# Two-layer modulated transformer encoder with three attention branches and gated FFN

A Trainium2 kernel in Tile, and a series of changes to it. Each change is traced through the code, then its result is given.

The kernel cuts the whole network into a list of weight items, each of which loads up to 256 rows of a weight matrix by DMA. Most items split their weights into a rounded part and a remainder on ScalarE and VectorE, so that three TensorE products accumulate in PSUM. Token half 0 of an item runs in its own iteration and token half 1 runs `LAG` iterations later, except for the first eight items and where `pend` is emptied at a flush or at the end of the list, and `later` postpones transposes by a fixed number of steps. Attention and most modulation work is attached to item indices through `side` and runs before the matmuls of that iteration. Tile adds the semaphores from the order in which the code accesses each tile, and each tag shares a fixed number of slots.

## The inputs

The reference program's inputs, by name, type and shape:

~~~text
x: float32 [1, 256, 1024]
c: float32 [1, 1024]
ada_w: float32 [2, 1024, 6144]
ada_b: float32 [2, 6144]
norm_mix_g: float32 [2, 1024]
norm_ffn_g: float32 [2, 1024]
w_in: float32 [2, 1024, 5024]
na_rpb: float32 [2, 4, 15, 31]
mla_q_norm_g: float32 [2, 256]
mla_kv_norm_g: float32 [2, 128]
mla_w_uq: float32 [2, 256, 384]
mla_w_ukv: float32 [2, 128, 512]
gqa_q_norm_g: float32 [2, 64]
gqa_k_norm_g: float32 [2, 64]
w_br_na: float32 [2, 256, 1024]
w_br_mla: float32 [2, 256, 1024]
w_br_gqa: float32 [2, 512, 1024]
w_out: float32 [2, 1024, 1024]
ffn_w_gate_up: float32 [2, 1024, 5632]
ffn_w_down: float32 [2, 2816, 1024]
final_norm_g: float32 [1024]
~~~

## The kernel

This version passes the check below.

~~~python
from contextlib import ExitStack
import numpy as np
import concourse.bass as bass
import concourse.tile as tile
from concourse import mybir
from concourse._compat import with_exitstack
F32 = mybir.dt.float32
F32R = mybir.dt.float32r
AF = mybir.ActivationFunctionType
ALU = mybir.AluOpType
AX = mybir.AxisListType
P = 128
L = 2
S = 256
D = 1024
NT = S // P
KC = D // P
W = 64
EPS = 1e-6
NEG = -3.0e38
FF = 2816
FFC = FF // P
LAG = 4
DC = 9
DEF = 8
DH = 10
DM = 4
SD = 2
DG = 4
DN = 4
@with_exitstack
def encoder_kernel(ctx: ExitStack, tc: tile.TileContext, x, consts, cols, rows, ada_b, rpb, ada_w, w_in,
                   w_uq, w_ukv, w_na, w_mla, w_gqa, w_out, w_gu, w_dn, fng, out):
    nc = tc.nc
    cpool = ctx.enter_context(tc.tile_pool(name="cpool", bufs=1))
    act = ctx.enter_context(tc.tile_pool(name="act", bufs=2))
    rawp = ctx.enter_context(tc.tile_pool(name="rawp", bufs=5))
    spl = ctx.enter_context(tc.tile_pool(name="spl", bufs=7))
    s4p = ctx.enter_context(tc.tile_pool(name="s4p", bufs=12))
    s2p = ctx.enter_context(tc.tile_pool(name="s2p", bufs=2))
    tmp = ctx.enter_context(tc.tile_pool(name="tmp", bufs=6))
    ppl = ctx.enter_context(tc.tile_pool(name="ppl", bufs=6))
    modp = ctx.enter_context(tc.tile_pool(name="modp", bufs=2))
    smp = ctx.enter_context(tc.tile_pool(name="smp", bufs=4))
    psmm = ctx.enter_context(tc.tile_pool(name="psmm", bufs=4, space=bass.MemoryType.PSUM))
    pstp = ctx.enter_context(tc.tile_pool(name="pstp", bufs=3, space=bass.MemoryType.PSUM))
    pso = ctx.enter_context(tc.tile_pool(name="pso", bufs=1, space=bass.MemoryType.PSUM))
    uid = [0]
    def nm(s):
        uid[0] += 1
        return f"{s}_{uid[0]}"
    def t4(shape, dtype=F32):
        return s4p.tile(shape, dtype, tag="s4", name=nm("s4"))
    def t2(shape, dtype=F32):
        return tmp.tile(shape, dtype, tag="tm", name=nm("tm"))
    def sm(n):
        return smp.tile([P, n], F32, tag=f"sm{n}", name=nm("sm"))
    def tpb():
        return pstp.tile([P, 512], F32, tag="tp", name=nm("tp"))
    x_sb = cpool.tile([P, NT, D], F32, name="x_sb")
    NCOL = cols.shape[1]
    cols_sb = cpool.tile([P, NCOL], F32, name="cols_sb")
    nc.sync.dma_start(cols_sb, cols)
    NCON = consts.shape[1]
    con = cpool.tile([P, NCON], F32, name="con")
    nc.sync.dma_start(con, consts)
    o = 0
    axC = con[:, o:o + 128].rearrange("p (t d) -> p t d", t=NT); o += 128
    axS = con[:, o:o + 128].rearrange("p (t d) -> p t d", t=NT); o += 128
    mlC = con[:, o:o + 64].rearrange("p (t d) -> p t d", t=NT); o += 64
    mlS = con[:, o:o + 64].rearrange("p (t d) -> p t d", t=NT); o += 64
    mask = con[:, o:o + 64]; o += 64
    ident = con[:, o:o + P]; o += P
    ones = cpool.tile([P, 1], F32, name="ones")
    nc.vector.memset(ones, 1.0)
    ones1 = cpool.tile([P, 2], F32R, name="ones1")
    nc.vector.tensor_copy(ones1, ones.to_broadcast([P, 2]))
    onesr = ones1[:, 0:1].to_broadcast([P, P])
    nhalf = cpool.tile([P, 8], F32, name="nhalf")
    nc.vector.memset(nhalf, -0.5)
    sc = cpool.tile([P, KC], F32, name="sc")
    nc.scalar.activation(sc, cols_sb[:, 0:KC], AF.Silu)
    def colp(l, kind, j0, n):
        base = KC + l * 64 + {"b": 0, "gm": 48, "gf": 56}[kind]
        return cols_sb[:, base + j0: base + j0 + n]
    def rstd_of(ms, n):
        r = sm(n)
        nc.gpsimd.tensor_tensor(out=r, in0=ms, in1=nhalf[:, 0:n], op=ALU.pow)
        return r
    mods = {}
    def col_mod(l, m, j0, n, acc):
        if (l, m) not in mods:
            mods[(l, m)] = modp.tile([P, KC], F32, tag=f"c{m}", name=nm("cm"))
        dst = mods[(l, m)][:, j0:j0 + n]
        ps = tpb()
        pv = ps.rearrange("p (j q) -> p j q", j=4)
        for j in range(n):
            nc.tensor.transpose(pv[:, j, :], acc[:, j * P:(j + 1) * P], ident)
        red = sm(4)[:, 0:n]
        nc.vector.tensor_reduce(out=red, in_=pv[:, 0:n, :], op=ALU.add, axis=AX.X)
        bcol = colp(l, "b", m * KC + j0, n)
        if m in (1, 4):
            r2 = sm(4)[:, 0:n]
            nc.vector.tensor_tensor(out=r2, in0=red, in1=bcol, op=ALU.add)
            g = colp(l, "gm" if m == 1 else "gf", j0, n)
            nc.vector.scalar_tensor_tensor(out=dst, in0=r2, scalar=1.0, in1=g, op0=ALU.add, op1=ALU.mult)
        else:
            nc.vector.tensor_tensor(out=dst, in0=red, in1=bcol, op=ALU.add)
    def ada_acc(acc, raw, kc0, nk):
        for j in range(nk):
            kc = kc0 + j
            if kc == 0:
                nc.vector.tensor_scalar_mul(acc, raw[:, j, :], sc[:, 0:1])
            else:
                nc.vector.scalar_tensor_tensor(out=acc, in0=raw[:, j, :], scalar=sc[:, kc:kc + 1], in1=acc,
                                               op0=ALU.mult, op1=ALU.add)
    def ada_quarter_load(l, m, q, u):
        c0 = m * D + q * 256
        raw = t4([P, 4, 256])
        nc.sync.dma_start(raw, ada_w[l, u * 512:(u + 1) * 512, c0:c0 + 256].rearrange("(k p) n -> p k n", p=P))
        return raw
    def ada_quarter_dve(l, ms, q, raws):
        accs = {m: modp.tile([P, 512], F32, tag="acc", name=nm("acc"))[:, 0:256] for m in ms}
        for kc in range(KC):
            for m in ms:
                ada_acc(accs[m], raws[(m, kc // 4)][:, kc % 4:kc % 4 + 1, :], kc, 1)
        for m in ms:
            col_mod(l, m, q * 2, 2, accs[m])
    def ada_quarter_pe(l, m, q, raws):
        if (l, m) not in mods:
            mods[(l, m)] = modp.tile([P, KC], F32, tag=f"c{m}", name=nm("cm"))
        ps = tpb()
        for kc in range(KC):
            nc.tensor.matmul(ps[0:1, 0:256], sc[:, kc:kc + 1], raws[(m, kc // 4)][:, kc % 4, :], start=(kc == 0),
                             stop=(kc == KC - 1))
        row = t2([1, 256])
        nc.scalar.copy(row, ps[0:1, 0:256])
        pc = tpb()
        for j in range(2):
            nc.tensor.matmul(pc[:, j:j + 1], row[0:1, j * P:(j + 1) * P], ones[0:1, 0:1], start=True, stop=True)
        nc.vector.tensor_tensor(out=mods[(l, m)][:, q * 2:q * 2 + 2], in0=pc[:, 0:2],
                                in1=colp(l, "b", m * KC + q * 2, 2), op=ALU.add)
    def ada_units(l, m, hf, row):
        st = {}
        def unit(u):
            def go():
                if u == 0:
                    st["acc"] = modp.tile([P, 512], F32, tag="acc", name=nm("acc"))
                raw = rawp.tile([P, 2, 512], F32, tag="raw", name=nm("raw"))
                c0 = m * D + hf * 512
                nc.sync.dma_start(raw, ada_w[l, u * 256:(u + 1) * 256, c0:c0 + 512].rearrange("(k p) n -> p k n", p=P))
                ada_acc(st["acc"], raw, 2 * u, 2)
                if u == 3:
                    fin()
            return go
        def fin():
            acc = st["acc"]
            if not row:
                later(DG, lambda: col_mod(l, m, hf * 4, 4, acc))
                return
            if hf == 0:
                mods[(l, m)] = modp.tile([P, D], F32, tag="G", name=nm("G"), bufs=1)
            bb = t2([P, 512])
            c0 = m * D + hf * 512
            nc.sync.dma_start(bb, ada_b[l, c0:c0 + 512].partition_broadcast(P))
            ah, al = t2([P, 512], F32R), t2([P, 512], F32R)
            split_to(ah, al, acc)
            def b_():
                ps = tpb()
                nc.tensor.matmul(ps, onesr, ah, start=True, stop=False)
                nc.tensor.matmul(ps, onesr, al, start=False, stop=True)
                nc.vector.tensor_tensor(out=mods[(l, m)][:, hf * 512:(hf + 1) * 512], in0=ps, in1=bb, op=ALU.add)
            later(DG, b_)
        return [unit(u) for u in range(4)]
    def act_tiles():
        return (act.tile([P, KC, S], F32R, tag="hi", name=nm("hi")),
                act.tile([P, KC, S], F32R, tag="lo", name=nm("lo")))
    def split_to(hi_ap, lo_ap, src):
        nc.scalar.copy(hi_ap, src)
        nc.vector.tensor_tensor(out=lo_ap, in0=src, in1=hi_ap.bitcast(F32), op=ALU.subtract)
    def sumsq(t, hf, ss):
        junk = t2([P, 512])
        nc.scalar.activation(junk, x_sb[:, t, hf * 512:(hf + 1) * 512], AF.Square, scale=1.0 / 32.0,
                             accum_out=ss[:, hf:hf + 1])
    def x_rstd(t, ss):
        ms = sm(1)
        nc.gpsimd.tensor_scalar(out=ms, in0=ss[:, 0:1], scalar1=ss[:, 1:2], scalar2=EPS, op0=ALU.add, op1=ALU.add)
        return rstd_of(ms, 1)
    def x_scaled(t, r, hf):
        xs = t2([P, 512])
        nc.vector.tensor_scalar_mul(xs, x_sb[:, t, hf * 512:(hf + 1) * 512], r)
        return xs
    def transposed(xs):
        ps = tpb()
        pv = ps.rearrange("p (j q) -> p j q", j=4)
        for j in range(4):
            nc.tensor.transpose(pv[:, j, :], xs[:, j * P:(j + 1) * P], ident)
        return pv
    def modulate(t, kc0, n, xT, A, B, hT):
        full = t2([P, 512])
        fv = full.rearrange("p (j q) -> p j q", j=4)
        for j in range(n + 1):
            if j < n:
                kc = kc0 + j
                nc.scalar.activation(fv[:, j, :], xT[:, j, :], AF.Identity, scale=A[:, kc:kc + 1], bias=B[:, kc:kc + 1])
            if j >= 1:
                kc = kc0 + j - 1
                split_to(hT[0][:, kc, t * P:(t + 1) * P], hT[1][:, kc, t * P:(t + 1) * P], fv[:, j - 1, :])
    def norm(t, ss, A, B, hT):
        r = x_rstd(t, ss)
        xs = [x_scaled(t, r, hf) for hf in range(2)]
        def b_():
            for hf in range(2):
                modulate(t, hf * 4, 4, transposed(xs[hf]), A, B, hT)
        later(DN, b_)
    items = []
    state = {}
    def add(srcs, nk, n, mm, post=None, pre=()):
        items.append(dict(srcs=srcs, nk=nk, n=n, mm=mm, post=post, pre=list(pre)))
        return items[-1]
    def load_split(it):
        nk, n = it["nk"], it["n"]
        raw = rawp.tile([P, 2, 512], F32, tag="raw", name=nm("raw"))
        c = 0
        for src in it["srcs"]:
            w = src.shape[1]
            nc.sync.dma_start(raw[:, 0:nk, c:c + w], src.rearrange("(k p) n -> p k n", p=P))
            c += w
        if it.get("native"):
            it["w"] = raw
            return
        hi = spl.tile([P, 2, 512], F32R, tag="whi", name=nm("whi"))
        lo = spl.tile([P, 2, 512], F32R, tag="wlo", name=nm("wlo"))
        split_to(hi[:, 0:nk, 0:n], lo[:, 0:nk, 0:n], raw[:, 0:nk, 0:n])
        it["w"] = (hi, lo)
    def group(units_src, nkc, n, lhs, post, kc0=0, pres=None):
        ps = {}
        nu = (nkc + 1) // 2
        for u in range(nu):
            nk = min(2, nkc - 2 * u)
            def mm(t, it, u=u, nk=nk):
                if u == 0:
                    ps[t] = psmm.tile([P, 512], F32, tag="mm", name=nm("mm"))
                if it.get("native"):
                    for j in range(nk):
                        kc = 2 * u + j
                        nc.tensor.matmul(ps[t][:, 0:n], state["hF"][kc // 4][:, kc % 4, t * P:(t + 1) * P],
                                         it["w"][:, j, 0:n], start=(kc == 0), stop=(kc == nkc - 1))
                    return
                hi, lo = it["w"]
                for j in range(nk):
                    kc = 2 * u + j
                    first, last = kc == 0, kc == nkc - 1
                    nc.tensor.matmul(ps[t][:, 0:n], lhs(t, 0, kc), hi[:, j, 0:n], start=first, stop=False)
                    nc.tensor.matmul(ps[t][:, 0:n], lhs(t, 0, kc), lo[:, j, 0:n], start=False, stop=False)
                    nc.tensor.matmul(ps[t][:, 0:n], lhs(t, 1, kc), hi[:, j, 0:n], start=False, stop=last)
            pf = None
            if u == nu - 1:
                pf = lambda t: post(t, ps[t])
            add(units_src(u), nk, n, mm, pf)
    def lhs_of(T, off=0):
        return lambda t, part, kc: T[part][:, off + kc, t * P:(t + 1) * P]
    def kslice(w2d, c0, n):
        return lambda u: [w2d[u * 256:(u + 1) * 256, c0:c0 + n]]
    side = {}
    flush = set()
    cur = [0]
    deferred = []
    def later(k, fn):
        deferred.append((cur[0] + k, fn))
    def run_due(now):
        due = [f for d, f in deferred if d <= now]
        deferred[:] = [(d, f) for d, f in deferred if d > now]
        for f in due:
            f()
    def at(i, fn):
        side.setdefault(i, []).append(fn)
    ssn = {}
    def new_ss(key):
        ssn[key] = {t: smp.tile([P, 2], F32, tag="ss", name=nm("ss")) for t in range(NT)}
        return ssn[key]
    def layer(l):
        st = state.setdefault(l, {})
        if "hT" not in st:
            st["hT"] = None
        i0 = len(items)
        def params():
            rw = cpool.tile([P, 384], F32, tag="rw", name=nm("rw"))
            nc.sync.dma_start(rw, rows[l, 0:384].partition_broadcast(P))
            st["rw"] = rw
            gg = t2([P, 128])
            nc.sync.dma_start(gg, rows[l, 384:512].partition_broadcast(P))
            for nme, g0 in (("q", 0), ("k", 64)):
                gC = cpool.tile([P, NT, 64], F32, tag=f"gC{nme}", name=nm("gC"))
                gS = cpool.tile([P, NT, 64], F32, tag=f"gS{nme}", name=nm("gS"))
                g = gg[:, g0:g0 + 64]
                nc.gpsimd.tensor_tensor(out=gC, in0=axC, in1=g.unsqueeze(1).to_broadcast([P, NT, 64]), op=ALU.mult)
                gSv = gS.rearrange("p t (a b i) -> p t a b i", a=2, b=2)
                axv = axS.rearrange("p t (a b i) -> p t a b i", a=2, b=2)
                gv = g.rearrange("p (a b i) -> p a b i", a=2, b=2)
                for t in range(NT):
                    for b in range(2):
                        nc.gpsimd.tensor_tensor(out=gSv[:, t, :, b, :], in0=axv[:, t, :, b, :], in1=gv[:, :, 1 - b, :],
                                                op=ALU.mult)
                st["gC" + nme], st["gS" + nme] = gC, gS
            st["kpe"] = cpool.tile([P, NT, 32], F32, tag="kpe", name=nm("kpe"))
            st["rq"] = cpool.tile([P, NT, 8], F32, tag="rq", name=nm("rq"))
        def na_bias():
            st["bias"] = []
            for t in range(NT):
                hk = t4([P, 16, W])
                for r in range(2):
                    base = rpb[l, 2 * t + r]
                    src = bass.AP(tensor=base.tensor, offset=base.offset, ap=[[1, W], [127, 16], [1, W]])
                    nc.sync.dma_start(hk[r * W:(r + 1) * W], src)
                b = t4([P, 16, W])
                rev = bass.AP(tensor=hk.tensor, offset=hk.offset + W - 1, ap=[list(hk.ap[0]), [W, 16], [-1, W]])
                for h in range(4):
                    nc.gpsimd.tensor_tensor(out=b[:, 4 * h:4 * h + 4, :], in0=rev[:, 4 * h:4 * h + 4, :],
                                            in1=mask.unsqueeze(1).to_broadcast([P, 4, W]), op=ALU.add)
                st["bias"].append(b)
        def lazy(key, shape):
            if key not in st:
                st[key] = t4(shape)
            return st[key]
        win = w_in[l]
        def post_g1(t, ps):
            c = t2([P, 416])
            nc.scalar.copy(c, ps[:, 0:416])
            junk = t2([P, 512])
            s = sm(2)
            nc.scalar.activation(junk[:, 0:256], c[:, 0:256], AF.Square, scale=1.0 / 16.0, accum_out=s[:, 0:1])
            nc.scalar.activation(junk[:, 256:384], c[:, 256:384], AF.Square, scale=float(128.0 ** -0.5),
                                 accum_out=s[:, 1:2])
            ms = sm(2)
            nc.vector.tensor_scalar_add(ms, s, EPS)
            r = rstd_of(ms, 2)
            rw = st["rw"]
            cn = t2([P, 384])
            nc.vector.scalar_tensor_tensor(out=cn[:, 0:256], in0=c[:, 0:256], scalar=r[:, 0:1], in1=rw[:, 0:256],
                                           op0=ALU.mult, op1=ALU.mult)
            nc.vector.scalar_tensor_tensor(out=cn[:, 256:384], in0=c[:, 256:384], scalar=r[:, 1:2], in1=rw[:, 256:384],
                                           op0=ALU.mult, op1=ALU.mult)
            def b_():
                tpt = tpb()
                tv = tpt.rearrange("p (j q) -> p j q", j=4)
                for j in range(3):
                    nc.tensor.transpose(tv[:, j, :], cn[:, j * P:(j + 1) * P], ident)
                cT = t4([P, 2, 3, P], F32R)
                st.setdefault("cT", {})[t] = cT
                split_to(cT[:, 0], cT[:, 1], tv[:, 0:3, :])
                kr = c[:, 384:416]
                kpe = st["kpe"][:, t, :]
                ab = t2([P, 2, 32])
                a, b = ab[:, 0], ab[:, 1]
                nc.gpsimd.tensor_tensor(out=a, in0=kr, in1=mlC[:, t, :], op=ALU.mult)
                for h in range(2):
                    nc.gpsimd.tensor_tensor(out=b[:, h * 16:(h + 1) * 16], in0=kr[:, (1 - h) * 16:(2 - h) * 16],
                                            in1=mlS[:, t, h * 16:(h + 1) * 16], op=ALU.mult)
                nc.gpsimd.tensor_tensor(out=kpe, in0=a, in1=b, op=ALU.add)
            later(DC, b_)
        def post_ga(t, ps):
            q = t2([P, 512])
            nc.scalar.copy(q, ps)
            def b_():
                tpt = tpb()
                tv = tpt.rearrange("p (j q) -> p j q", j=4)
                for j in range(4):
                    nc.tensor.transpose(tv[:, j, :], q[:, j * P:(j + 1) * P], ident)
                nc.scalar.copy(lazy("qkT", [P, 4, S])[:, :, t * P:(t + 1) * P], tv)
            later(DEF, b_)
        def rope64(dst, tmpv, xin, C, Sg, H):
            xv = xin.rearrange("p (h d) -> p h d", h=H)
            nc.vector.tensor_tensor(out=dst.rearrange("p (h d) -> p h d", h=H), in0=xv,
                                    in1=C.unsqueeze(1).to_broadcast([P, H, 64]), op=ALU.mult)
            x5 = xin.rearrange("p (h a b i) -> p h a b i", h=H, a=2, b=2)
            t5 = tmpv.rearrange("p (h a b i) -> p h a b i", h=H, a=2, b=2)
            s4 = Sg.rearrange("p (a b i) -> p a b i", a=2, b=2)
            for b in range(2):
                nc.vector.tensor_tensor(out=t5[:, :, :, b, :], in0=x5[:, :, :, 1 - b, :],
                                        in1=s4[:, :, b, :].unsqueeze(1).to_broadcast([P, H, 2, 16]), op=ALU.mult)
            nc.vector.tensor_tensor(out=dst, in0=dst, in1=tmpv, op=ALU.add)
        def post_gc(t, ps):
            g = lazy("gcv", [P, NT, 512])[:, t, :]
            nc.scalar.copy(g, ps)
            k = g[:, 256:384]
            junk = t2([P, 512])
            nc.scalar.activation(junk[:, 0:128], k, AF.Square, scale=0.125)
            ssk = sm(2)
            nc.vector.tensor_reduce(out=ssk, in_=junk[:, 0:128].rearrange("p (h d) -> p h d", h=2), op=ALU.add, axis=AX.X)
            ms = sm(2)
            nc.vector.tensor_scalar_add(ms, ssk, EPS)
            r = rstd_of(ms, 2)
            rt = t2([P, 512])
            rope64(rt[:, 0:128], rt[:, 128:256], k, st["gCk"][:, t, :], st["gSk"][:, t, :], 2)
            kd = rt[:, 256:512].rearrange("p (h u d) -> p h u d", h=2, u=2)
            for u in range(2):
                nc.vector.tensor_tensor(out=kd[:, :, u, :], in0=rt[:, 0:128].rearrange("p (h d) -> p h d", h=2),
                                        in1=r.unsqueeze(2).to_broadcast([P, 2, 64]), op=ALU.mult)
            def b_():
                tpt = tpb()
                tv = tpt.rearrange("p (j q) -> p j q", j=4)
                for j in range(2):
                    nc.tensor.transpose(tv[:, j, :], rt[:, 256 + j * P:256 + (j + 1) * P], ident)
                if t == 0:
                    st["kcT"] = s2p.tile([P, 2, S], F32, tag="s2", name=nm("kcT"))
                nc.scalar.copy(st["kcT"][:, :, t * P:(t + 1) * P], tv[:, 0:2, :])
            later(DEF, b_)
        def post_gd(t, ps):
            q = t2([P, 512])
            nc.scalar.copy(q, ps)
            a = t2([P, 512])
            nc.scalar.activation(a, q, AF.Square, scale=0.125)
            ssq = sm(8)
            nc.vector.tensor_reduce(out=ssq, in_=a.rearrange("p (h d) -> p h d", h=8), op=ALU.add, axis=AX.X)
            ms = sm(8)
            nc.vector.tensor_scalar_add(ms, ssq, EPS)
            r = rstd_of(ms, 8)
            nc.gpsimd.tensor_scalar_mul(st["rq"][:, t, :], r, 0.125)
            rt = t2([P, 512])
            rope64(rt, a, q, st["gCq"][:, t, :], st["gSq"][:, t, :], 8)
            def b_():
                tpt = tpb()
                tv = tpt.rearrange("p (j q) -> p j q", j=4)
                for j in range(4):
                    nc.tensor.transpose(tv[:, j, :], rt[:, j * P:(j + 1) * P], ident)
                nc.scalar.copy(lazy("qcT", [P, 4, S])[:, :, t * P:(t + 1) * P], tv)
            later(DEF, b_)
        def heads_T(src, dst, t):
            tpt = tpb()
            tv = tpt.rearrange("p (j q) -> p j q", j=4)
            for h in range(4):
                nc.tensor.transpose(tv[0:96, h, :], src[:, h * 96:(h + 1) * 96], ident)
            nc.scalar.copy(dst[0:96, :, t * P:(t + 1) * P], tv[0:96, :, :])
        def post_uq(t, ps):
            q = t2([P, 384])
            nc.scalar.copy(q, ps[:, 0:384])
            qv = q.rearrange("p (h d) -> p h d", h=4)
            pe = qv[:, :, 64:96]
            a = t2([P, 2, 4, 32])
            nc.vector.tensor_tensor(out=a[:, 0], in0=pe, in1=mlC[:, t, :].unsqueeze(1).to_broadcast([P, 4, 32]),
                                    op=ALU.mult)
            for b in range(2):
                nc.vector.tensor_tensor(out=a[:, 1, :, b * 16:(b + 1) * 16], in0=pe[:, :, (1 - b) * 16:(2 - b) * 16],
                                        in1=mlS[:, t, b * 16:(b + 1) * 16].unsqueeze(1).to_broadcast([P, 4, 16]),
                                        op=ALU.mult)
            nc.vector.tensor_tensor(out=pe, in0=a[:, 0], in1=a[:, 1], op=ALU.add)
            later(DEF, lambda: heads_T(q, lazy("qmT", [P, 4, S]), t))
        def post_ukv(t, ps):
            pv = ps.rearrange("p (h u d) -> p h u d", h=4, u=2)
            if t == 0:
                st["vb"] = s2p.tile([P, NT, 256], F32, tag="s2", name=nm("vb"))
            k = t2([P, 384])
            kv = k.rearrange("p (h d) -> p h d", h=4)
            nc.scalar.copy(st["vb"][:, t, :].rearrange("p (h d) -> p h d", h=4), pv[:, :, 1, :])
            nc.scalar.copy(kv[:, :, 0:64], pv[:, :, 0, :])
            nc.vector.tensor_copy(kv[:, :, 64:96], st["kpe"][:, t, :].unsqueeze(1).to_broadcast([P, 4, 32]))
            later(DEF, lambda: heads_T(k, lazy("kmT", [P, 4, S]), t))
        hlhs = lambda t, part, kc: st["hT"][part][:, kc, t * P:(t + 1) * P]
        clhs = lambda off: (lambda t, part, kc: st["cT"][t][:, part, off + kc, :])
        group(kslice(win, 768, 416), 8, 416, hlhs, post_g1)
        group(kslice(win, 0, 512), 8, 512, hlhs, post_ga)
        iGC = len(items)
        group(lambda u: [win[u * 256:(u + 1) * 256, 512:768], win[u * 256:(u + 1) * 256, 1696:1952]], 8, 512, hlhs,
              post_gc)
        if l == 0:
            a, b = items[i0:i0 + 4], items[i0 + 4:i0 + 8]
            items[i0:i0 + 8] = [v for ab in zip(a, b) for v in ab]
            for v in items[i0:i0 + 8]:
                v["native"] = True
        group(lambda u: [w_uq[l]], 2, 384, clhs(0), post_uq)
        group(lambda u: [w_ukv[l]], 1, 512, clhs(2), post_ukv)
        iGD = len(items)
        group(kslice(win, 1184, 512), 8, 512, hlhs, post_gd)
        iG = len(items)
        st["gate"] = {}
        def post_gate(gi):
            def f(t, ps):
                if t == 0:
                    st["gate"][gi] = t4([P, NT, 512])
                nc.scalar.activation(st["gate"][gi][:, t, :], ps, AF.Tanh, scale=0.5)
            return f
        for gi in range(6):
            group(kslice(win, 1952 + gi * 512, 512), 8, 512, hlhs, post_gate(gi))
        iB = len(items)
        def scores(branch, hs):
            ops = []
            for h in hs:
                if branch == "mla":
                    q = lambda t, h=h: st["qmT"][0:96, h, t * P:(t + 1) * P]
                    k = st["kmT"][0:96, h, :]
                else:
                    rows_ = slice((h % 2) * 64, (h % 2) * 64 + 64)
                    src, k = ("qkT", st["qkT"][rows_, 2 + h // 2, :]) if branch == "na" else \
                        ("qcT", st["kcT"][rows_, h // 4, :])
                    q = lambda t, h=h, rows_=rows_, src=src: st[src][rows_, h // 2, t * P:(t + 1) * P]
                ops.append((q, k, tpb().rearrange("p (t k) -> p t k", t=NT)))
            for t in range(NT):
                for q, k, sv in ops:
                    nc.tensor.matmul(sv[:, t, :], q(t), k, start=True, stop=True)
            return [sv for _, _, sv in ops]
        def softmax(branch, h, sv):
            pt = ppl.tile([P, NT, S], F32, tag="pp", name=nm("P"))
            src = sv
            if branch == "na":
                for t in range(NT):
                    nc.vector.scalar_tensor_tensor(
                        out=pt[:, t, :], in0=sv[:, t, :], scalar=0.125,
                        in1=st["bias"][t].rearrange("p (h r) c -> p h (r c)", h=4)[:, h, :],
                        op0=ALU.mult, op1=ALU.add)
                src = pt
            mx = sm(2)
            nc.vector.tensor_reduce(out=mx, in_=src, op=ALU.max, axis=AX.X, negate=True)
            scale = [1.0, 1.0]
            nb = mx
            if branch == "mla":
                scale = [float(96.0 ** -0.5)] * 2
                nb = sm(2)
                nc.vector.tensor_scalar_mul(nb, mx, scale[0])
            elif branch == "gqa":
                scale = [st["rq"][:, t, h:h + 1] for t in range(NT)]
                nb = sm(2)
                nc.vector.tensor_tensor(out=nb, in0=mx, in1=st["rq"][:, :, h], op=ALU.mult)
            rs = sm(2)
            for t in range(NT):
                nc.scalar.activation(pt[:, t, :], src[:, t, :], AF.Exp, bias=nb[:, t:t + 1], scale=scale[t],
                                     accum_out=rs[:, t:t + 1])
            rc = sm(2)
            nc.vector.reciprocal(rc, rs)
            for t in range(NT):
                nc.scalar.activation(pt[:, t, :], pt[:, t, :], AF.Copy, scale=rc[:, t:t + 1])
            return pt
        def attn_pair(branch, h0):
            pts, ptTs = [], [None, None]
            def s1():
                svs = scores(branch, (h0, h0 + 1))
                for i in range(2):
                    pts.append(softmax(branch, h0 + i, svs[i]))
            def s2(i):
                tv = tpb().rearrange("p (k q) -> p k q", k=NT)
                for k in range(NT):
                    for t in range(NT):
                        nc.tensor.transpose(tv[:, k, t * P:(t + 1) * P], pts[i][:, t, k * P:(k + 1) * P], ident)
                ptTs[i] = ppl.tile([P, NT, S], F32, tag="pp", name=nm("PT"))
                if i == 0:
                    nc.vector.tensor_copy(ptTs[i], tv)
                else:
                    nc.scalar.copy(ptTs[i], tv)
            def s3():
                j = (h0 % 4) // 2
                if j == 0:
                    st["o"] = pso.tile([P, 2, S], F32, tag="o", name=nm("o"))
                ov = st["o"]
                for k in range(NT):
                    for i in range(2):
                        h = h0 + i
                        if branch == "na":
                            v = st["gcv"][:, k, h * 64:(h + 1) * 64]
                        elif branch == "mla":
                            v = st["vb"][:, k, h * 64:(h + 1) * 64]
                        else:
                            v = st["gcv"][:, k, 384 + (h // 4) * 64:384 + (h // 4 + 1) * 64]
                        nc.tensor.matmul(ov[i * 64:(i + 1) * 64, j, :], v, ptTs[i][:, k, :], start=(k == 0),
                                         stop=(k == NT - 1))
                if j == 1:
                    if st.get("oT") is None:
                        st["oT"] = act_tiles()
                    c0 = {"na": 0, "mla": 2, "gqa": 4 + 2 * (h0 // 4)}[branch]
                    split_to(st["oT"][0][:, c0:c0 + 2, :], st["oT"][1][:, c0:c0 + 2, :], ov)
            return [s1, s3, lambda: s2(0), lambda: s2(1)]
        pairs = []
        for br in ("na", "mla", "gqa"):
            pairs += [attn_pair(br, h) for h in range(0, 8 if br == "gqa" else 4, 2)]
        s = iG
        span = (iB - 2) - s
        seq = []
        for p, tasks in enumerate(pairs):
            seq += [(4 * (p + d) + o, f) for (d, o), f in zip(((0, 0), (2, 1), (1, 2), (1, 3)), tasks)]
        nseq = max(k for k, _ in seq) + 1
        for k, f in sorted(seq, key=lambda v: v[0]):
            at(s + (k * span) // nseq, f)
        flush.add(i0)
        at(i0, params)
        at(i0 + 8, na_bias)
        st["m"] = {}
        def post_br(bi, cg):
            def f(t, ps):
                g = st["gate"][bi * 2 + cg][:, t, :]
                if bi == 0:
                    m = t2([P, 512])
                    st["m"][t] = m
                    nc.vector.scalar_tensor_tensor(out=m, in0=g, scalar=1.0, in1=ps, op0=ALU.add, op1=ALU.mult)
                    return
                m = st["m"][t]
                y = t2([P, 512])
                nc.vector.scalar_tensor_tensor(out=y, in0=g, scalar=1.0, in1=ps, op0=ALU.add, op1=ALU.mult)
                nc.gpsimd.tensor_tensor(out=m, in0=m, in1=y, op=ALU.add)
                if bi == 2:
                    if st.get("mT") is None:
                        st["mT"] = act_tiles()
                    def b_():
                        tpt = tpb()
                        tv = tpt.rearrange("p (j q) -> p j q", j=4)
                        for j in range(4):
                            nc.tensor.transpose(tv[:, j, :], m[:, j * P:(j + 1) * P], ident)
                        hi = st["mT"][0][:, cg * 4:cg * 4 + 4, t * P:(t + 1) * P]
                        lo = st["mT"][1][:, cg * 4:cg * 4 + 4, t * P:(t + 1) * P]
                        nc.scalar.mul(hi, tv, 0.5)
                        nc.vector.scalar_tensor_tensor(out=lo, in0=tv, scalar=0.5, in1=hi.bitcast(F32), op0=ALU.mult,
                                                       op1=ALU.subtract)
                    later(DM, b_)
            return f
        olhs = lambda off: (lambda t, part, kc: st["oT"][part][:, off + kc, t * P:(t + 1) * P])
        for cg in range(2):
            for bi, (wt, nk, off) in enumerate(((w_na[l], 2, 0), (w_mla[l], 2, 2), (w_gqa[l], 4, 4))):
                group(kslice(wt, cg * 512, 512), nk, 512, olhs(off), post_br(bi, cg))
        iO = len(items)
        flush.add(iO)
        def post_res(key, m, after, half=None):
            def f_(cg):
                def f(t, ps):
                    G = mods[(l, m)][:, cg * 512:(cg + 1) * 512]
                    xa = x_sb[:, t, cg * 512:(cg + 1) * 512]
                    y = t2([P, 512])
                    nc.vector.tensor_tensor(out=y, in0=ps, in1=G, op=ALU.mult)
                    nc.vector.tensor_tensor(out=xa, in0=xa, in1=y, op=ALU.add)
                    if key not in ssn:
                        new_ss(key)
                    sumsq(t, cg, ssn[key][t])
                    if cg == 1:
                        after(t)
                    elif half:
                        half(t)
                return f
            return f_
        def after_mix(t):
            if t == 0:
                st["h2T"] = act_tiles()
            norm(t, ssn[(l, "f")][t], mods[(l, 4)], mods[(l, 3)], st["h2T"])
        mlhs = lambda t, part, kc: st["mT"][part][:, kc, t * P:(t + 1) * P]
        pr = post_res((l, "f"), 2, after_mix)
        for cg in range(2):
            group(kslice(w_out[l], cg * 512, 512), 8, 512, mlhs, pr(cg))
        iF = len(items)
        flush.add(iF)
        st["hid"] = {}
        st["sg"] = {}
        flhs = lambda t, part, kc: st["h2T"][part][:, kc, t * P:(t + 1) * P]
        def hid_out(gi, n, t, sgv, up):
            hd = t2([P, 512])
            nc.vector.tensor_tensor(out=hd[:, 0:n], in0=sgv, in1=up, op=ALU.mult)
            nj = n // P
            def b_():
                tpt = tpb()
                tv = tpt.rearrange("p (j q) -> p j q", j=4)
                for j in range(nj):
                    nc.tensor.transpose(tv[:, j, :], hd[:, j * P:(j + 1) * P], ident)
                ht = t4([P, 2, 4, P], F32R)
                st["hid"][(gi, t)] = ht
                split_to(ht[:, 0, 0:nj], ht[:, 1, 0:nj], tv[:, 0:nj])
            later(DH, b_)
        def post_gt(gi):
            def f(t, ps):
                sg = t2([P, 512])
                nc.scalar.activation(sg, ps, AF.Silu)
                st["sg"][(gi, t)] = sg
            return f
        def post_up(gi):
            return lambda t, ps: hid_out(gi, 512, t, st["sg"][(gi, t)], ps)
        def post_last(t, ps):
            sg = t2([P, 512])
            nc.scalar.activation(sg[:, 0:256], ps[:, 0:256], AF.Silu)
            hid_out(5, 256, t, sg[:, 0:256], ps[:, 256:512])
        wg = w_gu[l]
        for gi in range(5):
            group(kslice(wg, gi * 512, 512), 8, 512, flhs, post_gt(gi))
            group(kslice(wg, FF + gi * 512, 512), 8, 512, flhs, post_up(gi))
        group(lambda u: [wg[u * 256:(u + 1) * 256, 2560:2816], wg[u * 256:(u + 1) * 256, FF + 2560:FF + 2816]], 8, 512,
              flhs, post_last)
        iD = len(items)
        def after_ffn(t):
            if l + 1 < L:
                s_ = state.setdefault(l + 1, {"hT": None})
                if t == 0:
                    s_["hT"] = act_tiles()
                norm(t, ssn[(l, "n")][t], mods[(l + 1, 1)], mods[(l + 1, 0)], s_["hT"])
            else:
                r = x_rstd(t, ssn[(l, "n")][t])
                for hf in range(2):
                    y = t2([P, 512])
                    if hf == 0:
                        nc.scalar.activation(y, state["xg"][t], AF.Copy, scale=r)
                    else:
                        nc.vector.scalar_tensor_tensor(out=y, in0=x_sb[:, t, 512:1024], scalar=r,
                                                       in1=state["fng"][:, 512:1024], op0=ALU.mult, op1=ALU.mult)
                    nc.sync.dma_start(out[t * P:(t + 1) * P, hf * 512:(hf + 1) * 512], y)
        def half_ffn(t):
            if l + 1 == L:
                xg = ppl.tile([P, 512], F32, tag="pp", name=nm("xg"))
                nc.gpsimd.tensor_tensor(out=xg, in0=x_sb[:, t, 0:512], in1=state["fng"][:, 0:512], op=ALU.mult)
                state.setdefault("xg", {})[t] = xg
        dlhs = lambda t, part, kc: st["hid"][(kc // 4, t)][:, part, kc % 4, :]
        pr2 = post_res((l, "n"), 5, after_ffn, half_ffn)
        for cg in range(2):
            group(kslice(w_dn[l], cg * 512, 512), FFC, 512, dlhs, pr2(cg))
        iE = len(items)
        def spread(units, a, b):
            n = len(units)
            for i, f in enumerate(units):
                at(a + (i * (b - a)) // n, f)
        spread([f for m, row in ((2, True), (4, False), (3, False)) for hf in range(2) for f in ada_units(l, m, hf, row)],
               i0 + 24, iB + 4)
        un = [f for hf in range(2) for f in ada_units(l, 5, hf, True)]
        if l + 1 < L:
            un += [f for m in (1, 0) for hf in range(2) for f in ada_units(l + 1, m, hf, False)]
        else:
            def load_fng():
                f = t4([P, D])
                nc.sync.dma_start(f, fng.partition_broadcast(P))
                state["fng"] = f
            at(iF + 30, load_fng)
        spread(un, iF + 10, iD)
    state[0] = {"hT": None}
    ss0 = new_ss((0, "m"))
    for l in range(L):
        layer(l)
    xT0 = {}
    rawq = {}
    def first_a():
        for u in range(2):
            rawq[(1, u)] = ada_quarter_load(0, 1, 0, u)
        for t in range(NT):
            nc.sync.dma_start(x_sb[:, t, :], x[t * P:(t + 1) * P, :])
        for u in range(2):
            rawq[(0, u)] = ada_quarter_load(0, 0, 0, u)
        for t in range(NT):
            for hf in range(2):
                sumsq(t, hf, ss0[t])
            r = x_rstd(t, ss0[t])
            for hf in range(2):
                xT0[(t, hf)] = ppl.tile([P, 4, P], F32, tag="pp", name=nm("xT"))
                nc.scalar.copy(xT0[(t, hf)], transposed(x_scaled(t, r, hf)))
        state[0]["hT"] = act_tiles()
    def first_q(q):
        if q == 0:
            ada_quarter_dve(0, (1,), 0, rawq)
            ada_quarter_pe(0, 0, 0, rawq)
        else:
            raws = {(m, u): ada_quarter_load(0, m, q, u) for u in range(2) for m in (1, 0)}
            ada_quarter_dve(0, (1, 0), q, raws)
        A, B, hT = mods[(0, 1)], mods[(0, 0)], state[0]["hT"]
        if q % 2 == 0:
            state.setdefault("hF", []).append(spl.tile([P, 4, S], F32, tag="wlo" if q else "whi", name=nm("hF")))
        hF = state["hF"][q // 2]
        for j in range(2):
            kc = 2 * q + j
            for t in range(NT):
                nc.scalar.activation(hF[:, kc % 4, t * P:(t + 1) * P], xT0[(t, q // 2)][:, kc % 4, :], AF.Identity,
                                     scale=A[:, kc:kc + 1], bias=B[:, kc:kc + 1])
        k0 = (2 * q) % 4
        later(SD, lambda: split_to(hT[0][:, 2 * q:2 * q + 2, :], hT[1][:, 2 * q:2 * q + 2, :], hF[:, k0:k0 + 2, :]))
    def run_mm(t, i):
        it = items[i]
        it["mm"](t, it)
        if it["post"]:
            it["post"](t)
    def step(t, i):
        run_due(cur[0])
        run_mm(t, i)
        cur[0] += 1
    pend = []
    for i, it in enumerate(items):
        if i in flush:
            while pend:
                step(1, pend.pop(0))
        if i == 0:
            first_a()
            first_q(0)
        if i < 6 and i % 2 == 0:
            first_q(i // 2 + 1)
        for f in side.get(i, ()):
            f()
        load_split(it)
        if len(pend) >= LAG:
            step(1, pend.pop(0))
        step(0, i)
        pend.append(i)
        if i < 8:
            step(1, pend.pop(0))
    while pend:
        step(1, pend.pop(0))
    run_due(10 ** 9)
def _tables():
    f = np.float32
    t = np.arange(S)
    pos_t, pos_r, pos_c = t.astype(f), (t // W).astype(f), (t % W).astype(f)
    def cs(pos):
        half = 16
        inv = f(1.0) / (f(10000.0) ** (np.arange(half, dtype=f) / f(half)))
        ang = (pos[:, None] * inv[None, :]).astype(f)
        c, s = np.cos(ang).astype(f), np.sin(ang).astype(f)
        return np.concatenate([c, c], 1), np.concatenate([-s, s], 1)
    rC, rS = cs(pos_r)
    cC, cS = cs(pos_c)
    mC, mS = cs(pos_t)
    axC, axS = np.concatenate([rC, cC], 1), np.concatenate([rS, cS], 1)
    def tok(a):
        return a.reshape(NT, P, -1).transpose(1, 0, 2).reshape(P, -1)
    q = np.arange(P) % W
    ws = np.clip(q - 8, 0, W - 16)
    kc = np.arange(W)
    valid = (kc[None, :] >= ws[:, None]) & (kc[None, :] < ws[:, None] + 16)
    mask = np.where(valid, 0.0, NEG).astype(f)
    return np.ascontiguousarray(np.concatenate([tok(axC), tok(axS), tok(mC), tok(mS), mask, np.eye(P, dtype=f)], 1),
                                dtype=f)
def _layout(inputs):
    a = {k: np.ascontiguousarray(v) for k, v in inputs.items()}
    def col(v):
        return v.reshape(-1, P).T
    cols = np.concatenate([col(a["c"].reshape(D))] + [
        np.concatenate([col(a["ada_b"][l]), col(a["norm_mix_g"][l]), col(a["norm_ffn_g"][l])], 1) for l in range(L)], 1)
    rows = np.concatenate([a["mla_q_norm_g"], a["mla_kv_norm_g"], a["gqa_q_norm_g"], a["gqa_k_norm_g"]], 1)
    rp = np.zeros((L, 4, 15, 127), np.float32)
    rp[..., 48:79] = a["na_rpb"]
    rp = rp[..., ::-1]
    rp = np.stack([rp[:, :, 7 - r:11 - r] for r in range(4)], 1).reshape(L, 4, 16, 127)
    return [
        ("x", a["x"].reshape(S, D)), ("consts", _tables()), ("cols", cols), ("rows", rows), ("ada_b", a["ada_b"]),
        ("rpb", rp), ("ada_w", a["ada_w"]), ("w_in", a["w_in"]), ("w_uq", a["mla_w_uq"]), ("w_ukv", a["mla_w_ukv"]),
        ("w_na", a["w_br_na"]), ("w_mla", a["w_br_mla"]), ("w_gqa", a["w_br_gqa"]), ("w_out", a["w_out"]),
        ("w_gu", a["ffn_w_gate_up"]), ("w_dn", a["ffn_w_down"]), ("fng", a["final_norm_g"]),
    ]
def kernel(**inputs):
    import concourse.bacc as _bacc
    from concourse.bass_utils import run_bass_kernel_spmd as _run
    nc = _bacc.Bacc("TRN2", target_bir_lowering=False, num_devices=1)
    arrays, args = {}, []
    for name, arr in _layout(inputs):
        arr = np.ascontiguousarray(arr)
        arrays[f"in_{name}_dram"] = arr
        args.append(nc.dram_tensor(f"in_{name}_dram", arr.shape, mybir.dt.from_np(arr.dtype), kind="ExternalInput").ap())
    args.append(nc.dram_tensor("out_0_dram", (S, D), F32, kind="ExternalOutput").ap())
    with tile.TileContext(nc) as tc:
        encoder_kernel(tc, *args)
    r = _run(nc, [arrays], core_ids=[0])
    return r.results[0]["out_0_dram"].reshape(1, S, D)
~~~

## The check

Each version is built for the chip and then run in the instruction-level simulator with its race detector on. The run must end, and the outputs must be finite and agree with the reference within bounds. A version can fail by a data race (a PSUM bank conflict among them), a semaphore race, a deadlock, NaN or inf, wrong values, a read of memory that it has not written, or a refusal by the build. The simulator fills memory that was never written with NaN and refuses most reads of bytes that still belong to an earlier tile. Tile gives a tile its slot at its first write; tiles of one tag take their slots in the order in which the code first writes them, while other ready work may be reordered; a deadlock over slots is found when the kernel is built.

## Change 1, to the kernel above

~~~diff
--- before.py
+++ after.py
@@ -594,7 +594,7 @@
                 m = st["m"][t]
                 y = t2([P, 512])
                 nc.vector.scalar_tensor_tensor(out=y, in0=g, scalar=1.0, in1=ps, op0=ALU.add, op1=ALU.mult)
-                nc.gpsimd.tensor_tensor(out=m, in0=m, in1=y, op=ALU.add)
+                nc.vector.tensor_tensor(out=m, in0=m, in1=y, op=ALU.add)
                 if bi == 2:
                     if st.get("mT") is None:
                         st["mT"] = act_tiles()
@@ -697,7 +697,7 @@
         def half_ffn(t):
             if l + 1 == L:
                 xg = ppl.tile([P, 512], F32, tag="pp", name=nm("xg"))
-                nc.gpsimd.tensor_tensor(out=xg, in0=x_sb[:, t, 0:512], in1=state["fng"][:, 0:512], op=ALU.mult)
+                nc.vector.tensor_tensor(out=xg, in0=x_sb[:, t, 0:512], in1=state["fng"][:, 0:512], op=ALU.mult)
                 state.setdefault("xg", {})[t] = xg
         dlhs = lambda t, part, kc: st["hid"][(kc // 4, t)][:, part, kc % 4, :]
         pr2 = post_res((l, "n"), 5, after_ffn, half_ffn)
~~~

The branch accumulation into `m` in `post_br` and the product that fills `xg` in `half_ffn` are issued on VectorE instead of GpSimd, with operands unchanged. Two things are to be checked: whether each in-place add into `m` is ordered before the deferred transposes that read it, and whether the slots of tags `tm` and `pp` can be released without work queued behind these instructions on VectorE.

For `bi` 0 a VectorE `scalar_tensor_tensor` writes `m`; for `bi` 1 and 2 another writes `y`, and the add rewrites `m`. `later(DM, b_)` is called after the last add, so the TensorE transposes of `m` stand behind it in the code and wait on its semaphore. The add now follows its producer on one engine. The Trainium skill's VectorE page says that the drain does not protect such a read; Tile tracks this dependency too and supplies the wait. The order holds.

The add is the only reader of `y` and first-writes no tile, so it waits for no slot, and `y` is released once it has run. At most three `m` tiles and one current `y` need the six `tm` slots, because `b_` follows four steps after the last add.

The `xg` product does first-write a `pp` tile. By then every `s3` has been issued, in the gate items, so two `xg` tiles meet six slots. Their reader is the ScalarE `AF.Copy`, and no `pp` tile is written afterwards. Nothing waits for the release of an `xg` tile, and the slots that the two take are freed by work issued earlier.

Verdict: it passes the check.

Result: the version passed the check.

## Change 2, to the kernel above

~~~diff
--- before.py
+++ after.py
@@ -574,11 +574,15 @@
         s = iG
         span = (iB - 2) - s
         seq = []
-        for p, tasks in enumerate(pairs):
-            seq += [(4 * (p + d) + o, f) for (d, o), f in zip(((0, 0), (2, 1), (1, 2), (1, 3)), tasks)]
-        nseq = max(k for k, _ in seq) + 1
-        for k, f in sorted(seq, key=lambda v: v[0]):
-            at(s + (k * span) // nseq, f)
+        for p in range(len(pairs) + 2):
+            if p < len(pairs):
+                seq.append(pairs[p][0])
+            if p >= 2:
+                seq.append(pairs[p - 2][1])
+            if 1 <= p <= len(pairs):
+                seq += pairs[p - 1][2:]
+        for i, f in enumerate(seq):
+            at(s + (i * span) // len(seq), f)
         flush.add(i0)
         at(i0, params)
         at(i0 + 8, na_bias)
~~~

The attention tasks keep their relative order but are placed by their index in a dense list over `span`, instead of by a computed slot number over `nseq`. Two things are to be checked: whether the tiles of tag `pp` can be released in the order in which later tasks need them, and whether both token halves of `qmT` and `kmT` are written before the first `mla` call of `scores`.

The dense list issues `s1` of pair p, `s3` of pair p-2 and both `s2` of pair p-1, the order that the sorted numbers gave. When `s1` of pair 2 comes, two `pt` of pair 1 and two `PT` of pair 0 hold four of the six `pp` slots. The `pp` tiles can be released in time.

In layer 0, `iG` is 18, `span` is 22 and `seq` has 32 entries. The first `mla` `s1` has index 4, so it lands at item 18 + 88 // 32 = 20. From item 12 on, iteration i runs steps 2i-4 and 2i-3. Token half 1 of items 12 (`w_uq`) and 13 (`w_ukv`) runs at steps 28 and 30, and `DEF` = 8 puts its `heads_T` at steps 36 and 38. Iteration 20 calls its `side` functions before step 36.

The first `t` = 0 matmul then reads `st["kmT"][0:96, h, :]`, whose columns 128 to 255 no earlier instruction has written. All twelve `s4` slots held `ada_w` quarters before, so those bytes belong to an earlier tile. The second half of `qmT` is missing too, but only the later `t` = 1 matmuls read it.

Verdict: it reads memory that it has not written, or goes out of bounds.

Result: the version read memory that it had not written, or went out of bounds.

~~~text
RuntimeError: Attempt to read data for sbuf tensor s4_179_731 (id: 161) accessed memory that's potentially conflicting with
  - s4_79_357 (line 53, id: 76)
~~~

## Change 3, to the kernel above

~~~diff
--- before.py
+++ after.py
@@ -300,7 +300,7 @@
                 gv = g.rearrange("p (a b i) -> p a b i", a=2, b=2)
                 for t in range(NT):
                     for b in range(2):
-                        nc.gpsimd.tensor_tensor(out=gSv[:, t, :, b, :], in0=axv[:, t, :, b, :], in1=gv[:, :, 1 - b, :],
+                        nc.vector.tensor_tensor(out=gSv[:, t, :, b, :], in0=axv[:, t, :, b, :], in1=gv[:, :, 1 - b, :],
                                                 op=ALU.mult)
                 st["gC" + nme], st["gS" + nme] = gC, gS
             st["kpe"] = cpool.tile([P, NT, 32], F32, tag="kpe", name=nm("kpe"))
@@ -316,7 +316,7 @@
                 b = t4([P, 16, W])
                 rev = bass.AP(tensor=hk.tensor, offset=hk.offset + W - 1, ap=[list(hk.ap[0]), [W, 16], [-1, W]])
                 for h in range(4):
-                    nc.gpsimd.tensor_tensor(out=b[:, 4 * h:4 * h + 4, :], in0=rev[:, 4 * h:4 * h + 4, :],
+                    nc.vector.tensor_tensor(out=b[:, 4 * h:4 * h + 4, :], in0=rev[:, 4 * h:4 * h + 4, :],
                                             in1=mask.unsqueeze(1).to_broadcast([P, 4, W]), op=ALU.add)
                 st["bias"].append(b)
         def lazy(key, shape):
~~~

The multiplications that fill `gS` in `params` and the mask additions that fill `b` in `na_bias` move from GpSimd to VectorE. Two things are to be checked: whether VectorE, reading `hk` through the reversed pattern `rev`, touches only elements that the DMAs wrote, and whether the `s4` slots for `hk` and `b` become free without work queued behind these additions on VectorE.

Two DMAs fill each `hk`, partitions 0 to 63 and 64 to 127, with all 16 × 64 elements of a row. `rev` starts at element 63, steps `W` over 16 rows and -1 over 64 columns, so it names elements 0 to 1023 once each. The Trainium skill's VectorE page gives fp32 `tensor_tensor` the 1× mode, which accepts any stride. `rev` is built on `hk.tensor`, so the additions wait for the DMAs. Only written elements are read.

Before item 8 of layer 0, sixteen `ada_w` quarters have passed through the twelve `s4` slots, and their readers were issued by iteration 4. The additions therefore wait only for earlier work. Each `hk` is freed by its own four additions. Each `b` is freed by the `na` softmax at items 18 and 20; until then `gcv`, two `cT`, `qkT`, `qmT` and `kmT` join the two `b`, eight of twelve slots.

In layer 1, the flush at `i0` issues every matmul that reads the twelve `hid` tiles before `na_bias`. No slot wait points behind the additions.

Verdict: it passes the check.

Result: the version passed the check.

## Change 4, to the kernel above

~~~diff
--- before.py
+++ after.py
@@ -73,9 +73,8 @@
     ident = con[:, o:o + P]; o += P
     ones = cpool.tile([P, 1], F32, name="ones")
     nc.vector.memset(ones, 1.0)
-    ones1 = cpool.tile([P, 2], F32R, name="ones1")
-    nc.vector.tensor_copy(ones1, ones.to_broadcast([P, 2]))
-    onesr = ones1[:, 0:1].to_broadcast([P, P])
+    onesr = cpool.tile([P, P], F32R, name="onesr")
+    nc.vector.tensor_copy(onesr, ones.to_broadcast([P, P]))
     nhalf = cpool.tile([P, 8], F32, name="nhalf")
     nc.vector.memset(nhalf, -0.5)
     sc = cpool.tile([P, KC], F32, name="sc")
@@ -351,9 +350,9 @@
                 split_to(cT[:, 0], cT[:, 1], tv[:, 0:3, :])
                 kr = c[:, 384:416]
                 kpe = st["kpe"][:, t, :]
-                ab = t2([P, 2, 32])
-                a, b = ab[:, 0], ab[:, 1]
+                a = sm(32)
                 nc.gpsimd.tensor_tensor(out=a, in0=kr, in1=mlC[:, t, :], op=ALU.mult)
+                b = sm(32)
                 for h in range(2):
                     nc.gpsimd.tensor_tensor(out=b[:, h * 16:(h + 1) * 16], in0=kr[:, (1 - h) * 16:(2 - h) * 16],
                                             in1=mlS[:, t, h * 16:(h + 1) * 16], op=ALU.mult)
~~~

A full `[P, P]` tile `onesr` replaces the broadcast view of `ones1`, and the rotary temporaries `a` and `b` become two `sm(32)` tiles instead of halves of one `tm` tile. Two things are to be checked: whether `a` and `b` keep their slots until the add into `kpe` has read them, and whether all pools together fit in an SBUF partition.

Each call of `b_` in `post_g1` takes one `sm(32)` tile for `a` and one for `b`, and the add into `kpe` reads both a few lines later. Tag `sm32` has four slots, enough for both token halves, and a slot is released only after that add. The temporaries keep their slots as long as needed.

With tiles padded to 32 bytes per partition, `onesr` takes 512 bytes where `ones1` took 32, so `cpool` needs 15552. The other pools opened before `smp` need 32768 (`act`), 20480 (`rawp`), 57344 (`spl`), 49152 (`s4p`), 4096 (`s2p`), 12288 (`tmp`), 12288 (`ppl`) and 8448 (`modp`). Dropping `ab` saves nothing, because a `tm` slot is sized by the 512-column tiles. The sum is 212416.

The Trainium skill's SBUF page leaves 224 - 16 = 208 KiB, or 212992 bytes, so at most 576 remain. `smp` holds `sm1`, `sm2`, `sm4`, `sm8` and `ss` at 32 bytes and `sm32` at 128, times four buffers: 1152 bytes. The last SBUF pool does not fit.

Verdict: the build refuses it.

Result: the version was refused by the build.

~~~text
ValueError: Not enough space for pool "smp" with 1.125 kb per partition, max_allocated=0 in MemoryType.SB. There was 0.40625 kb per partition left
  Pool allocated at kernel.py:44
  line 843, in kernel: encoder_kernel(tc, *args)
~~~

## Change 5, to the kernel above

~~~diff
--- before.py
+++ after.py
@@ -26,6 +26,7 @@
 DH = 10
 DM = 4
 SD = 2
+DO = 2
 DG = 4
 DN = 4
 @with_exitstack
@@ -39,7 +40,7 @@
     s4p = ctx.enter_context(tc.tile_pool(name="s4p", bufs=12))
     s2p = ctx.enter_context(tc.tile_pool(name="s2p", bufs=2))
     tmp = ctx.enter_context(tc.tile_pool(name="tmp", bufs=6))
-    ppl = ctx.enter_context(tc.tile_pool(name="ppl", bufs=6))
+    ppl = ctx.enter_context(tc.tile_pool(name="ppl", bufs=5))
     modp = ctx.enter_context(tc.tile_pool(name="modp", bufs=2))
     smp = ctx.enter_context(tc.tile_pool(name="smp", bufs=4))
     psmm = ctx.enter_context(tc.tile_pool(name="psmm", bufs=4, space=bass.MemoryType.PSUM))
~~~

The pool `ppl` goes from six buffers to five, and a constant `DO` is added that no line reads. Two things are to be checked: whether the four `xT0` tiles can be live together in tag `pp`, and whether `s3` of an earlier pair can release a `pp` slot before the second `pt` of a later pair's `s1` must be written.

`first_a` writes four `xT0` tiles, one per token half and column half. `first_q(1)` and `first_q(3)` hold their last reads, the latter in iteration 4, and the next `pp` tile is written at item 18. Four tiles fit in five slots. No line reads `DO`.

When `s1` of pair p, from p = 2 on, begins, two `pt` of pair p-1 and two `PT` of pair p-2 hold four slots. The first new `pt` takes the fifth, and the second, first written by the `AF.Exp` activation, waits. `s3` of pair p-2 is next in `seq`; its matmuls read `PT` tiles and values already written, and the previous `o` was evacuated by earlier code. They read no new `pt`.

For p = 2, `s1` sits at item 22 and `s3` at item 23. The weight split and matmuls between them touch other tags, so they are ready and may pass the blocked activation; no `pp` tile is first written between. `s3` then frees two slots: the second `pt` takes one, `s2(0)` the other, and its transposes free one for `s2(1)`.

Verdict: it passes the check.

Result: the version passed the check.
